# A change to a kernel

A Trainium2 kernel in raw Bass. Each change is traced through the code before it is run; then its result is given, and at the end why.

## The inputs

From the reference program:

~~~python
D_MODEL = 2048
BATCH = 1
SEQ = 256
DEPTH = 1
CHUNK = 64
N_MIXERS = 4
CONV_KERNEL = 31
LN_EPS = 1e-5
RWKV_HEAD_DIM = 64
RWKV_HEADS = D_MODEL // RWKV_HEAD_DIM
DECAY_LORA = 96
AAA_LORA = 96
GATE_LORA = 256
GN_EPS = 64e-5
SHORT_KERNEL = 3
FOX_HEAD_DIM = 128
FOX_HEADS = D_MODEL // FOX_HEAD_DIM
Q_BLOCK = 128
D_FF = 4 * D_MODEL
RMS_EPS = 1e-6
HEAD_DIM = 128
N_GDN_HEADS = 8
N_MOBA_HEADS = 8
GDN_WIDTH = N_GDN_HEADS * HEAD_DIM
MOBA_WIDTH = N_MOBA_HEADS * HEAD_DIM
MIX_WIDTH = GDN_WIDTH + MOBA_WIDTH
IN_PROJ_WIDTH = 4 * GDN_WIDTH + 2 * N_GDN_HEADS + 3 * MOBA_WIDTH
GDN_CONV = 4
GDN_CHUNK = 64
MOBA_BLOCK = 256
MOBA_TOPK = 3
MOBA_Q_CHUNK = 64
REL_BUCKETS = 32
REL_MAX_DIST = 128
MEM_LEN = 256
N_XATTN_HEADS = 4
XATTN_WIDTH = N_XATTN_HEADS * HEAD_DIM
D_FF_2 = 5632
FFN_CONV = 3
EPS = 1e-6
NEG = -1e30
_drawn_inputs = setup_inputs
def setup_inputs(seed=0):
    out = dict(first_inputs(seed))
    for name, value in second_inputs(seed + 1).items():
        if name != "x":
            out[name + "_2"] = value
    return out
def setup_inputs(seed=0):
    import zlib
    import numpy as np
    out = dict(_drawn_inputs(seed))
    spreads = {}
    factors = {'norm1_g': 3.925,
     'norm2_g': 2.963,
     'cc_b_in': 3.185,
     'cc_ln_g': 3.297,
     'cc_ln_b': 3.362,
     'mix_norm_g_2': 3.254,
     'gdn_norm_g_2': 8.0,
     'moba_norm_g_2': 4.376,
     'xattn_norm_g_2': 8.0,
     'mem_norm_g_2': 8.0,
     'ffn_norm_g_2': 12.363,
     'ffn_conv_b_2': 18.167,
     'final_norm_g_2': 7.895}
    for name, (base, spread) in spreads.items():
        noise = np.random.default_rng([zlib.crc32(name.encode()), seed]).standard_normal(out[name].shape)
        drawn = base * np.exp(spread * noise) if base else spread * noise
        out[name] = __import__('jax').numpy.asarray(drawn.astype(out[name].dtype))
    for name, factor in factors.items():
        out[name] = (out[name] * factor).astype(out[name].dtype)
    return out
~~~

## The kernel

This version passes the check below. Parts that the changes do not touch are left out, as marked.

~~~python
from contextlib import ExitStack
import numpy as np
import concourse.bass as bass
from concourse import mybir
F32 = mybir.dt.float32
F32R = mybir.dt.float32r
ALU = mybir.AluOpType
ACT = mybir.ActivationFunctionType
AX = mybir.AxisListType
P = 128
T = 256
TT = T // P
D = 2048
KT = D // P
COLS = 512
CT = COLS // P
# ... lines 17 to 29 left out
CHUNK = 64
# ... lines 31 to 39 left out
def rel_buckets(distance):
    max_exact = BUCKETS // 2
    nf = np.maximum(distance, 1).astype(np.float32)
# ... lines 43 to 49 stand in the diff
    same = (i // CHUNK) == (j // CHUNK)
    out = {
        "identity": i == j,
        "ones": np.ones((P, P), bool),
        "cumsum": same & (i <= j),
        "same_chunk": same,
# ... lines 56 to 66 stand in the diff
    hot = (rel_buckets(np.maximum(distance, 0))[None, :] == np.arange(BUCKETS)[:, None]).astype(np.float32)
    neg = np.where(distance >= 0, 0, NEG).astype(np.float32)
    return hot, np.broadcast_to(neg, (NM, BIAS_W)).copy()
# ... lines 70 to 75 left out
    at, n = {}, 0
    for name, tiles in VECTORS:
        at[name] = n
        n += tiles
    for name, tiles, taps in FILTERS:
        at[name] = n
# ... lines 82 to 84 left out
class Signal:
    def __init__(self, handle, step=1):
        self.handle, self.step, self.count, self.values, self.rehearsing = handle, step, 0, {}, True
    def mark(self, *key):
        self.count += self.step
        if key:
            self.values[key] = self.count
        return self.handle, self.step
    def note(self, *key):
        self.values[key] = self.count
    def at(self, *key):
        if self.rehearsing:
            return self.handle, self.values.get(key, 1)
        return self.handle, self.values[key]
# ... lines 99 to 106 left out
        before = self.holder.get(i)
        self.holder[i], self.place[key] = key, i
        return self.buffers[i], self.given.get(before, [])
    def at(self, *key):
        return self.buffers[self.place.get(key, 0)]
    def give(self, key, *signals):
        self.given[key] = [s.last() for s in signals]
class Threads:
# ... lines 115 to 120 left out
    def step(self):
        for work in list(self.live):
# ... lines 123 to 139 left out
    def __init__(self, hi, lo, both=None):
        self.hi, self.lo, self.both = hi, lo, both
# ... lines 142 to 164 left out
STRIP = P // CT
EARLY = KT // SLOT_K * 2
WARM = 5
WIDE_K = SLOT_K * COLS // PAIR
class Kernel:
    def __init__(self, nc, stack, dram):
        self.nc, self.stack, self.dram = nc, stack, dram
        self.signals = []
        self.pe_done, self.act_done, self.dve_done, self.pool_done = (
            self.new_signal(n) for n in ("pe_done", "act_done", "dve_done", "pool_done"))
# ... lines 175 to 183 left out
        self.rings = [self.acc, self.bank, self.sq, self.tmp, self.gate, self.glu, self.ffn_pad, self.ffn_gate] = [
            Ring(b) for b in (self.acc_buf, self.bank_buf, self.sq_buf, self.tmp_buf, self.gate_buf, self.glu_buf,
                              self.ffn_pad_buf, self.ffn_gate_buf)]
        self.rewind()
    def new_signal(self, name, step=1):
        self.signals.append(Signal(self.stack.enter_context(self.nc.semaphore(name)), step))
# ... lines 190 to 192 left out
    def psum(self, name, shape):
        return self.stack.enter_context(self.nc.psum_tensor(name, shape, F32))[:]
    def col(self, name, i, n=1):
# ... lines 196 to 201 stand in the diff
            self.normed = self.sbuf("h_plain", [P, KT, T], F32, early)
        self.h = side_by_side(self.sbuf("h_operand", [P, KT, 2, T], F32R))
        self.mem_k = self.sbuf("mem_k", [P, NX, T])
# ... lines 205 to 212 left out
        self.sq_buf = [self.sbuf("squares", [P, CT, T])]
        self.tmp_buf = [self.sbuf(f"scratch{i}", [P, CT, T]) for i in range(2)]
        self.square_sum = [b.rearrange("p k t -> p (k t)") for b in self.tmp_buf]
        rows = self.sbuf("rows", [P, 2, T])
        self.row = {norm: rows[:, i % 2, :] for i, norm in enumerate(NORMS)}
        self.double_gain = self.sbuf("double_gain", [P, KT])
        self.mask = self.sbuf("masks", [P, len(MASKS), P])
# ... lines 220 to 236 left out
        first, second = (b.rearrange("p k t -> p (k t)") for b in self.tmp_buf)
# ... lines 238 to 259 left out
        by_token = lambda x: x.rearrange("p k t -> p (k t)").rearrange("p (t h n) -> p t h n", t=TT, h=CT)
        self.v_beta = self.o = [by_token(x[:, 3]) for x in self.inputs]
        self.z_tok = [by_token(z) for z in self.z]
# ... lines 263 to 272 stand in the diff
        self.cross_q = self.inputs[0][:, 0]
        self.cross_e = [x.rearrange("p k t -> p (k t)") for x in (*(self.inputs[1][:, 1 + i] for i in range(3)), self.inputs[0][:, 1])]
# ... lines 275 to 292 left out
    def plan(self):
        d = self.dram
        self.parts, self.slots, self.on_pool, self.order = [], {}, [], {}
        def product(key, name, col, pool, k0=0, n=D):
            first = len(self.parts)
# ... lines 298 to 301 left out
        def wide(key, name, col, k0=0, n=D, in_turn=False):
            steps, rows = [], range(k0, k0 + n, WIDE_K * P)
# ... lines 304 to 310 left out
        for b in range(D // PAIR):
            first = len(self.parts)
# ... lines 313 to 356 left out
def by_head(bank):
    return bank.rearrange("p (h n) -> p h n", h=CT)
def four(mask):
    return mask.unsqueeze(1).broadcast_to([P, CT, P])
def cut(t):
    return slice(t * P, (t + 1) * P)
# ... lines 363 to 383 left out
def act_hi(k, act, i):
# ... lines 385 to 389 left out
    act.activation(k.w_hi[i % SPLIT], raw_of(k, i), ACT.Copy).then_inc(*k.act_done.mark("w_hi", i))
def dve_lo(k, dve, i):
# ... lines 392 to 394 left out
    dve.tensor_tensor(k.w_lo[i % SPLIT], raw_of(k, i), k.w_hi[i % SPLIT].bitcast(F32), ALU.subtract).then_inc(
        *k.dve_done.mark("w_lo", i))
def pool_lo(k, pool, i):
# ... lines 398 to 400 left out
    pool.tensor_tensor(k.w_lo[i % SPLIT], k.w_raw[i % RAW], k.w_hi[i % SPLIT].bitcast(F32), ALU.subtract).then_inc(
        *k.pool_done.mark("w_lo", i))
def pe_product(k, pe, key, x, ready, tokens_out=False, k_tiles=range(KT), held=None, opening=True, closing=True,
# ... lines 404 to 410 left out
    for s, i in enumerate(k.slots[key]):
        hi, lo = k.w_hi[i % SPLIT], k.w_lo[i % SPLIT]
        pe.wait_ge(*k.lo_done(i))
        for part in range(TT if tokens_out else CT):
            for kk in range(SLOT_K):
# ... lines 416 to 428 left out
                for j, (stationary, moving) in enumerate(triples):
                    first = opening and n_k == 0 and j == 0
# ... lines 431 to 436 left out
def pe_plain_product(k, pe, key, x, ready, tokens_out=False, every=CT):
# ... lines 438 to 440 left out
    for s, i in enumerate(k.slots[key]):
        w = k.w_raw[i % RAW]
        pe.wait_ge(*k.w_landed[i % RAW].at(i))
        for part in range(TT if tokens_out else CT):
            for kk in range(SLOT_K):
# ... lines 446 to 449 left out
                first, final = kt == 0, kt == KT - 1
# ... lines 451 to 502 left out
    sums = psum.rearrange("p (k a t) -> p k a t", a=2, t=T)
    return sums[:, :, 0, :], sums[:, :, 1, :]
def act_first_row(k, act, out, key, half):
    act.wait_ge(*k.pe_done.at(*key, half))
    act.activation(out, two_rows(k.acc.at(*key, half))[0], ACT.Copy).then_inc(*k.act_done.mark("first row", *key, half))
def dve_second_row(k, dve, out, key, half):
    dve.wait_ge(*k.act_done.at("first row", *key, half))
    dve.tensor_tensor(out, out, two_rows(k.acc.at(*key, half))[1], ALU.add).then_inc(*k.dve_done.mark("rows added", *key, half))
    k.acc.give((*key, half), k.dve_done)
def dve_wide_residual(k, dve, key, b, half, before):
# ... lines 513 to 516 left out
    for n, row in enumerate(two_rows(k.acc.at(*key, half))):
        if n:
            dve.wait_ge(*k.dve_done.last())
        dve.tensor_tensor(x, x, row, ALU.add).then_inc(*k.dve_done.mark("added", *key, half))
# ... lines 521 to 538 left out
def act_part(k, act, x, g, n, src, made, name):
    act.wait_ge(*made)
    act.activation(x.hi[:, g * CT:g * CT + n, :], src, ACT.Copy).then_inc(*k.act_done.mark("hi", name, g))
def dve_part(k, dve, x, g, n, src, name):
    hi = x.hi[:, g * CT:g * CT + n, :]
    dve.wait_ge(*k.act_done.at("hi", name, g))
    dve.tensor_tensor(x.lo[:, g * CT:g * CT + n, :], src, hi.bitcast(F32), ALU.subtract).then_inc(
        *k.dve_done.mark("lo", name, g))
def act_pair(k, act, x, n, src, made, name):
    act.wait_ge(*made)
    act.activation(x.hi[:, n * PT:(n + 1) * PT, :], src, ACT.Copy).then_inc(*k.act_done.mark("hi", name, n))
def dve_pair(k, dve, x, n, src, name):
    hi = x.hi[:, n * PT:(n + 1) * PT, :]
    dve.wait_ge(*k.act_done.at("hi", name, n))
    dve.tensor_tensor(x.lo[:, n * PT:(n + 1) * PT, :], src, hi.bitcast(F32), ALU.subtract).then_inc(*k.dve_done.mark("lo", name, n))
def act_squares(k, act, name, g, src, made, gain=None, into=0):
# ... lines 555 to 580 left out
            dve.tensor_tensor(out[:, 0:n], out[:, 0:n], out[:, n:2 * n], ALU.add).then_inc(*k.dve_done.mark("sums", name))
def pe_total(k, pe, norm):
    bank, free = k.bank.take("total", norm)
# ... lines 584 to 600 left out
        done = dve.scalar_tensor_tensor(out=out[:, t, :], in0=src[:, t, :], scalar=k.col(gain, g * CT + t), in1=k.row[norm],
                                        op0=ALU.mult, op1=ALU.mult)
# ... lines 603 to 622 left out
def dve_residual(k, dve, key, b, acc, before, bias=None):
# ... lines 624 to 629 left out
        done = dve.tensor_tensor(x, x, y, ALU.add)
# ... lines 631 to 636 left out
def tiles_of(b, half):
    first = b * CT + (half or 0) * PT
# ... lines 639 to 644 left out
        done = act.activation(x.hi[:, n, :], k.x[:, n, :], ACT.Copy, scale=gain_column(k, gain, n))
# ... lines 646 to 650 left out
        done = dve.scalar_tensor_tensor(out=x.lo[:, n, :], in0=k.x[:, n, :], scalar=gain_column(k, gain, n),
                                        in1=x.hi[:, n, :].bitcast(F32), op0=ALU.mult, op1=ALU.subtract)
# ... lines 653 to 658 left out
def dve_prepare_then_squares(k, dve, norm, b, gain, x):
    def work():
# ... lines 661 to 673 left out
        tiles = slice(n * PT, (n + 1) * PT)
# ... lines 675 to 682 left out
        tiles = slice(g * CT, (g + 1) * CT)
# ... lines 684 to 691 left out
    bank, free = k.bank.take("total", norm)
# ... lines 693 to 708 left out
def pe_conformer(k, pe):
# ... lines 710 to 715 left out
        bank, free = k.bank.take("mem column")
# ... lines 717 to 725 left out
        bank, free = k.bank.take("bias rows")
# ... lines 727 to 733 left out
    def add_to_mean(b):
        bank = k.bank.at("mean")
        pe.wait_ge(*k.dve_done.at("u", b))
        pe.wait_ge(*k.dve_done.at("u", b + 1))
        for n in range(CT):
            t, rows = b * PT + n, slice(n * STRIP, (n + 1) * STRIP)
# ... lines 740 to 758 left out
        bank, free = k.bank.take("variance")
# ... lines 760 to 783 left out
def act_conformer(k, act):
# ... lines 785 to 826 left out
        columns = k.bank.at("mem column")[:, 0:T].rearrange("p (t n) -> p t n", t=TT)[:, :, 0]
# ... lines 828 to 830 left out
    def gates(b):
# ... lines 832 to 840 left out
        for t in range(PT):
            src = psum[:, t * T:(t + 1) * T] if b else g[:, t, :]
# ... lines 843 to 898 left out
def dve_conformer(k, dve):
    dve.memset(k.mean, 0.0).then_inc(*k.dve_done.mark("zeros"))
    for bank in k.bank_buf:
# ... lines 902 to 922 left out
    def convolve(b):
        src = k.glu.at(b)
# ... lines 925 to 1016 left out
    def low(b):
# ... lines 1018 to 1020 left out
        dve.tensor_tensor(k.conv_operand.lo[:, part, :], k.u[:, part, :], hi, ALU.subtract).then_inc(
# ... lines 1022 to 1029 left out
    dve.wait_ge(*k.bias_stored.at("one row"))
    def add(b):
        before = [k.act_done.at("squares", "norm1", b), k.x_landed[PT * b].at(0), k.x_landed[PT * b + 1].at(0)]
# ... lines 1033 to 1092 left out
def dve_mlp(k, dve):
    def scale(c, b, half):
# ... lines 1095 to 1097 left out
        dve.wait_ge(*k.dve_done.at("rows added", "w1", c, b, half))
# ... lines 1099 to 1108 left out
    def add(c, b, half):
        before = [k.dve_done.at("added", "w2", c - 1, b, half)] if c else [k.act_done.at("squares", "norm2", b)]
# ... lines 1111 to 1127 left out
    bank, free = k.bank.take("total", "mix_norm")
# ... lines 1129 to 1132 left out
        done = pe.matmul(bank[:, n * T:(n + 1) * T], k.m("ones"), k.square_sum[n][:, 0:T], start=True, stop=True)
# ... lines 1134 to 1155 left out
    dve.tensor_tensor(r2, r2, r1, ALU.mult).then_inc(*k.dve_done.mark("row", "mix_norm"))
# ... lines 1157 to 1164 left out
def pe_gates(k, pe):
# ... lines 1166 to 1168 left out
    bank, free = k.bank.take("token column")
# ... lines 1170 to 1173 left out
        done = pe.transpose(bank[:, cut(t)], k.row["mix_norm"][:, cut(t)], k.m("identity"))
    done.then_inc(*k.pe_done.mark("token column"))
    yield
    bank, free = k.bank.take("b and a")
    for f in free:
        pe.wait_ge(*f)
    pe.wait_ge(*k.pool_done.at("w_ba padded"))
# ... lines 1181 to 1190 left out
    bank, free = k.bank.take("b and a turned")
    for f in free:
        pe.wait_ge(*f)
    pe.wait_ge(*k.act_done.at("b and a rows"))
    for t in range(TT):
        done = pe.transpose(bank[:, t * n:(t + 1) * n], k.ba_rows[:, cut(t)], k.m("identity")[0:n, 0:n])
# ... lines 1197 to 1201 left out
    bank, free = k.bank.take("sums of g")
# ... lines 1203 to 1211 left out
    for odd, at in ((0, bank[:, NCH * NG:]), (1, ends)):
# ... lines 1213 to 1217 left out
def act_gates(k, act):
    n = 2 * NG
    act.wait_ge(*k.landed["w_ba"].at(0))
    act.activation(k.w_ba_hi[:, 0:KT * n], k.w_ba, ACT.Copy).then_inc(*k.act_done.mark("w_ba_hi"))
    act.wait_ge(*k.landed["heads"].at(0))
# ... lines 1223 to 1227 left out
    columns = k.bank.at("token column")[:, 0:T].rearrange("p (t n) -> p t n", t=TT)[:, :, 0]
    act.activation(k.token_col, columns, ACT.Copy).then_inc(*k.act_done.mark("token column"))
# ... lines 1230 to 1232 left out
    act.activation(k.ba_rows, k.bank.at("b and a")[0:n, 0:T], ACT.Copy).then_inc(*k.act_done.mark("b and a rows"))
# ... lines 1234 to 1250 left out
    act.activation(ab, ab, ACT.Ln, bias=k.m("ones")[:, 0:1]).then_inc(*k.act_done.mark("softplus log"))
# ... lines 1252 to 1256 left out
    for odd, src in ((0, k.bank.at("sums of g")[:, NCH * NG:]), (1, k.bank.at("ends of odd chunks"))):
        act.activation(k.ends[:, :, odd, :], src[:, 0:TT * NG].rearrange("p (t n) -> p t n", t=TT), ACT.Exp).then_inc(
# ... lines 1259 to 1264 left out
def dve_gates(k, dve):
# ... lines 1266 to 1268 left out
    dve.tensor_tensor(k.w_ba_lo[:, 0:KT * n], k.w_ba, k.w_ba_hi[:, 0:KT * n].bitcast(F32), ALU.subtract).then_inc(
# ... lines 1270 to 1274 left out
    dve.wait_ge(*k.landed["heads"].at(0))
    dve.tensor_tensor(e, k.ba[:, :, NG:2 * NG], wide(k.dt_bias), ALU.add).then_inc(*k.dve_done.mark("a plus bias"))
    dve.wait_ge(*k.act_done.at("beta exp"))
    dve.tensor_scalar(k.beta, k.beta, 1.0, None, ALU.add).then_inc(*k.dve_done.mark())
# ... lines 1279 to 1281 left out
    dve.scalar_tensor_tensor(out=sp, in0=e, scalar=0.0, in1=ab, op0=ALU.max, op1=ALU.add).then_inc(*k.dve_done.mark())
# ... lines 1283 to 1289 left out
    bank = k.bank.at("sums of g")
# ... lines 1291 to 1295 left out
    dve.wait_ge(*k.dve_done.last())
    dve.tensor_tensor(k.k_decay, whole, k.cum, ALU.subtract).then_inc(*k.dve_done.mark("k_decay log"))
# ... lines 1298 to 1312 stand in the diff
            pe.wait_ge(*f)
        return bank
    yield
    bank = open_bank("sums of squares", g)
    for n, name in enumerate("qk"):
        pe.wait_ge(*k.act_done.at("squares", name, g))
        for h in heads:
            done = pe.matmul(bank[h * STRIP:(h + 1) * STRIP, n * T:(n + 1) * T], k.m("ones")[:, 0:STRIP], k.qk_squares[n][:, h, :],
# ... lines 1321 to 1323 left out
    bank = open_bank("sums turned", g)
    pe.wait_ge(*k.act_done.at("rows of sums", g))
    for n in range(2 * TT):
        done = pe.transpose(bank[:, cut(n)], k.sums_by_row[:, cut(n)], k.m("identity"))
    done.then_inc(*k.pe_done.mark("sums turned", g))
    yield
    for t in range(TT):
        bank = open_bank("rows", g, t)
# ... lines 1332 to 1334 left out
        done.then_inc(*k.pe_done.mark("rows", g, t))
    yield
    for t in range(TT):
        bank = open_bank("kk", g, t)
        for h, r in in_halves:
            keys = kt[:, h, cut(t)][:, r]
            done = pe.matmul(by_head(bank)[r, h, r], keys, keys, start=True, stop=True)
        done.then_inc(*k.pe_done.mark("kk", g, t))
        bank = open_bank("qk", g, t)
        for h, r in in_halves:
            done = pe.matmul(by_head(bank)[r, h, r], qt[:, h, cut(t)][:, r], kt[:, h, cut(t)][:, r], start=True, stop=True)
# ... lines 1346 to 1356 stand in the diff
            done = pe.transpose(bank[:, cut(h)], k.qk_t[t][:, h, :], k.m("identity"))
        done.then_inc(*k.pe_done.mark("qk turned", g, t))
        yield
    for t in range(TT):
        bank = open_bank("k turned", g, t)
        for h in heads:
# ... lines 1363 to 1394 stand in the diff
        done.then_inc(*k.pe_done.mark("v", g, t))
        bank = open_bank("w", g, t)
        pe.wait_ge(*k.act_done.at("kb", g, t))
        for h in heads:
            done = pe.matmul(bank[:, cut(h)], k.kb[:, t, h, :], k.u_t[t][:, h, :], start=True, stop=True)
        done.then_inc(*k.pe_done.mark("w", g, t))
    yield
    def carried(c):
        t, r, bank = c // TT, half_of(c), open_bank("carried", g, c)
# ... lines 1404 to 1409 left out
        bank = k.bank.at("inter", g, t) if c == 3 else open_bank("inter", g, t)
# ... lines 1411 to 1421 left out
        bank = open_bank("grown", g, c)
# ... lines 1423 to 1430 left out
    def intra(t):
        bank = open_bank("intra", g, t)
        pe.wait_ge(*k.dve_done.at("v new", g, 2 * t + 1))
        pe.wait_ge(*k.act_done.at("qk turned", g, t))
# ... lines 1435 to 1454 left out
def act_delta(k, act, g):
    heads = range(CT)
# ... lines 1457 to 1465 left out
    act.activation(k.sums_by_row, k.bank.at("sums of squares", g), ACT.Copy).then_inc(*k.act_done.mark("rows of sums", g))
    k.bank.give(("sums of squares", g), k.act_done)
    act.wait_ge(*k.dve_done.at("g"))
    for t in range(TT):
        for h in heads:
            c = g * CT + h
            act.activation(k.u_t[t][:, h, :], k.m("cumsum"), ACT.Copy, scale=k.g[:, t, c:c + 1]).then_inc(
                *k.act_done.mark("g by column", g, t))
    yield
    bank = k.bank.at("sums turned", g).rearrange("p (n t h r) -> p n t h r", n=2, t=TT, h=CT)
# ... lines 1476 to 1483 left out
    for t in range(TT):
        d = k.decay[t]
        act.wait_ge(*k.dve_done.at("decay log", g, t))
        for h in heads:
            act.activation(d[:, h, :], d[:, h, :], ACT.Exp, bias=k.cum[:, t, g * CT + h:g * CT + h + 1]).then_inc(
                *k.act_done.mark("decay", g, t))
    yield
# ... lines 1491 to 1499 stand in the diff
        yield
    for t in range(TT):
        bank = k.bank.at("k turned", g, t)
        act.wait_ge(*k.pe_done.at("k turned", g, t))
        act.wait_ge(*k.dve_done.at("factors", g))
        for h in heads:
            c = g * CT + h
            act.activation(k.kb[:, t, h, :], bank[:, cut(h)], ACT.Copy, scale=k.beta_decay[:, t, c:c + 1]).then_inc(
                *k.act_done.mark("kb", g, t))
        for h in heads:
            c = g * CT + h
            act.activation(k.kd[:, t, h, :], bank[:, cut(h)], ACT.Copy, scale=k.k_decay[:, t, c:c + 1]).then_inc(
                *k.act_done.mark("kd", g, t))
# ... lines 1513 to 1524 stand in the diff
        act.wait_ge(*k.pe_done.at("v", g, t))
        act.activation(k.a[t], by_head(k.bank.at("v", g, t)), ACT.Copy).then_inc(*k.act_done.mark("v", g, t))
        k.bank.give(("v", g, t), k.act_done)
        act.wait_ge(*k.pe_done.at("w", g, t))
        act.activation(k.a_t[t], by_head(k.bank.at("w", g, t)), ACT.Copy).then_inc(*k.act_done.mark("w", g, t))
        k.bank.give(("w", g, t), k.act_done)
    yield
    def inter(t):
        bank, rows = k.bank.at("inter", g, t), slice(0, P) if t else slice(CHUNK, P)
        act.wait_ge(*k.pe_done.at("inter", g, 2 * t + 1))
        for h in heads:
            c = g * CT + h
            act.activation(k.o[g][rows, t, h, :], bank[rows, cut(h)], ACT.Copy, scale=k.grown[rows, t, c:c + 1]).then_inc(
# ... lines 1538 to 1548 left out
    for t in range(TT):
        act.wait_ge(*k.dve_done.at("o", g, t))
        for h in heads:
            c = g * CT + h
            act.activation(k.decay[t][:, h, :], k.o[g][:, t, h, :], ACT.Square, accum_out=k.o_small[:, 0, t, c:c + 1]).then_inc(
# ... lines 1554 to 1559 left out
    act.activation(root, root, ACT.Exp, scale=-0.5).then_inc(*k.act_done.mark("o roots", g))
    yield
    yield
# ... lines 1563 to 1574 stand in the diff
    dve.wait_ge(*k.act_done.at("logs", g))
    dve.tensor_scalar(k.half_log[:, :, hs], k.logs[:, 1, :, hs], 0.5, None, ALU.mult).then_inc(*k.dve_done.mark("half log", g))
    unit_q, unit_k = k.unit[:, 0, :, hs], k.unit[:, 1, :, hs]
    dve.wait_ge(*k.dve_done.at("half log", g))
    for t in range(TT):
        dve.wait_ge(*k.act_done.at("g by column", g, t))
        for h in heads:
            c = g * CT + h
            u = k.u_t[t][:, h, :]
            done = dve.scalar_tensor_tensor(out=u, in0=k.m("identity"), scalar=k.half_log[:, t, c:c + 1], in1=u, op0=ALU.mult,
# ... lines 1585 to 1593 left out
    for t in range(TT):
        dve.wait_ge(*k.pe_done.at("rows", g, t))
        dve.tensor_tensor(k.decay[t], four(k.m("causal_neg")), by_head(k.bank.at("rows", g, t)), ALU.subtract).then_inc(
# ... lines 1597 to 1599 left out
    for t in range(TT):
        bank = k.bank.at("kk", g, t)
        dve.wait_ge(*k.pe_done.at("kk", g, t))
        dve.wait_ge(*k.pe_done.at("sums turned", g))
        dve.wait_ge(*k.act_done.at("decay", g, t))
        for h in heads:
            c = g * CT + h
            done = dve.scalar_tensor_tensor(out=k.a[t][:, h, :], in0=bank[:, cut(h)], scalar=k.beta_unit[:, t, c:c + 1],
                                            in1=k.decay[t][:, h, :], op0=ALU.mult, op1=ALU.mult)
        done.then_inc(*k.dve_done.mark("a", g, t))
        k.bank.give(("kk", g, t), k.dve_done)
# ... lines 1611 to 1643 stand in the diff
        t, r = c // TT, half_of(c)
        v = k.a[t]
        dve.wait_ge(*k.pe_done.at("carried", g, c))
        dve.wait_ge(*k.act_done.at("v", g, t))
        dve.tensor_tensor(v[r], v[r], by_head(k.bank.at("carried", g, c))[r], ALU.subtract).then_inc(*k.dve_done.mark("v new", g, c))
        k.bank.give(("carried", g, c), k.dve_done)
    def grow(c):
        t, bank = c // TT, k.bank.at("grown", g, c)
        dve.wait_ge(*k.pe_done.at("grown", g, c))
        if c == 0:
            dve.tensor_copy(state_of(k, c), by_head(bank)).then_inc(*k.dve_done.mark("state", g, c))
# ... lines 1655 to 1662 left out
    def out(t):
        o, bank = k.o[g][:, t], by_head(k.bank.at("intra", g, t))
        dve.wait_ge(*k.pe_done.at("intra", g, t))
        dve.wait_ge(*k.act_done.at("inter", g, t))
        if t == 0:
            first, rest = slice(0, CHUNK), slice(CHUNK, P)
            dve.tensor_copy(o[first], bank[first]).then_inc(*k.dve_done.mark())
            dve.tensor_tensor(o[rest], o[rest], bank[rest], ALU.add).then_inc(*k.dve_done.mark("o", g, t))
        else:
            dve.tensor_tensor(o, o, bank, ALU.add).then_inc(*k.dve_done.mark("o", g, t))
# ... lines 1673 to 1697 left out
    for t in range(TT):
        factor = k.o_small[:, 0, t, hs].unsqueeze(2).broadcast_to([P, CT, HD])
        done = dve.tensor_tensor(k.o[g][:, t], k.o[g][:, t], factor, ALU.mult)
    done.then_inc(*k.dve_done.mark("normed o", g))
    yield
    yield
# ... lines 1704 to 1716 stand in the diff
def pe_turn(k, pe, name, g, src, ready):
    for half in range(2):
        bank, free = k.bank.take(name, g, half)
# ... lines 1720 to 1722 left out
        for n in range(CT):
            h, t = half * 2 + n // TT, n % TT
            done = pe.transpose(bank[:, cut(n)], src(t, h), k.m("identity"))
# ... lines 1726 to 1732 left out
def pe_moba(k, pe, h):
# ... lines 1734 to 1736 left out
    blocks = [(0, 0, 0), (1, 0, P), (1, 1, 2 * P)]
    def open_bank(*key):
        bank, free = k.bank.take(*key)
        for f in free:
            pe.wait_ge(*f)
        return bank
    bank = open_bank("moba", "scores", h)
# ... lines 1744 to 1746 left out
        done = pe.matmul(bank[:, t * P:t * P + (t + 1) * P], q[:, cut(t)], keys[:, 0:(t + 1) * P], start=True, stop=True)
# ... lines 1748 to 1751 left out
    bank = open_bank("moba", "turned", h)
    pe.wait_ge(*k.act_done.at("moba", "exp", h))
    for i, (t, n, at) in enumerate(blocks):
        done = pe.transpose(bank[:, cut(i)], e[:, at:at + P], k.m("identity"))
    done.then_inc(*k.pe_done.mark("moba", "turned", h))
    yield
    bank = open_bank("moba", "out", h)
    pe.wait_ge(*k.act_done.at("moba", "turned", h))
    pe.wait_ge(*k.act_done.at("moba", 4 + g))
    for i, (t, n, at) in enumerate(blocks):
        done = pe.matmul(bank[:, cut(t)], p_t[:, cut(i)], k.v_own[:, n, own], start=n == 0, stop=n == t)
    done.then_inc(*k.pe_done.mark("moba", "out", h))
    yield
def act_moba(k, act, h):
# ... lines 1766 to 1776 left out
    act.activation(p_t[:, 0:3 * P], k.bank.at("moba", "turned", h)[:, 0:3 * P], ACT.Copy).then_inc(*k.act_done.mark("moba", "turned", h))
    k.bank.give(("moba", "turned", h), k.act_done)
    yield
    bank = k.bank.at("moba", "out", h)
    act.wait_ge(*k.pe_done.at("moba", "out", h))
    act.activation(k.mq[g][:, h % CT, :], bank[:, 0:T], ACT.Copy).then_inc(*k.act_done.mark())
    for t in range(TT):
        act.activation(e[:, cut(t)], bank[:, cut(t)], ACT.Square, accum_out=small[:, 2, t:t + 1]).then_inc(
# ... lines 1785 to 1787 left out
def dve_moba(k, dve, h):
    e, small, bias = k.moba_e[h % 3][:, 0:512], k.moba_small[:, h], k.bias_sb[:, h, :]
    src = k.bank.at("moba", "scores", h)
# ... lines 1791 to 1796 left out
    for t in range(TT):
        seg = slice(t * P, t * P + (t + 1) * P)
        dve.scalar_tensor_tensor(out=e[:, seg], in0=src[:, seg], scalar=HD ** -0.5, in1=bias[:, (1 - t) * P:T], op0=ALU.mult,
                                 op1=ALU.add).then_inc(*k.dve_done.mark("moba", "biased", h))
# ... lines 1801 to 1828 left out
def dve_moba_norm(k, dve, g):
# ... lines 1830 to 1834 left out
    dve.scalar_tensor_tensor(out=root, in0=root, scalar=HD * 1e-6, in1=squares, op0=ALU.mult, op1=ALU.add).then_inc(
        *k.dve_done.mark("moba sums", g))
    dve.wait_ge(*k.act_done.at("moba roots", g))
    rows = k.mq[g].rearrange("p h (t n) -> p (h t) n", t=TT)
    factor = root.rearrange("p h t -> p (h t)").unsqueeze(2).broadcast_to([P, CT * TT, HD])
    dve.tensor_tensor(rows, rows, factor, ALU.mult).then_inc(*k.dve_done.mark("moba normed", g))
# ... lines 1841 to 1845 left out
def in_turn(heads, depth, then=None):
    waiting, live = list(heads), []
# ... lines 1848 to 1868 left out
    yield from counted(in_turn([head(h) for h in range(CT)], 3))
    yield from counted(norm(0))
    yield from counted(idle(max(0, SECOND_HEADS_AT - steps)))
    yield from counted(in_turn([head(h) for h in range(CT, NM)], 3, norm(1)))
# ... lines 1873 to 1909 left out
def act_mixer(k, act):
    d = k.dram
    def start():
# ... lines 1913 to 1916 left out
        act.dma_start(k.dt_bias, d["dt_bias"].partition_broadcast(P)).then_inc(*k.landed["heads"].mark(0))
        act.dma_start(k.a_log, d["a_log"].partition_broadcast(P)).then_inc(*k.landed["heads"].mark(0))
# ... lines 1919 to 1941 left out
    def copy_tokens(b):
# ... lines 1943 to 1945 left out
        for t in range(TT):
            act.activation(half[:, t, :], psum[:, t * COLS:(t + 1) * COLS], ACT.Copy, scale=k.token_col[:, t:t + 1]).then_inc(
# ... lines 1948 to 1982 left out
def dve_mixer(k, dve):
# ... lines 1984 to 1987 left out
    def taps(g, part, out):
        for j in range(GDN_K):
            for t in range(CT):
                w = k.col("gdn_conv_w_2", (part * NG + g * CT + t) * GDN_K + j)
                tap = k.pad[:, t, j:j + T]
                if j == 0:
                    dve.wait_ge(*k.dve_done.at("padded", g, part))
                    if t == 0 and g == 0 and part == 0:
                        dve.wait_ge(*k.pool_done.at("pad zeros"))
# ... lines 1997 to 2025 left out
    def add(b):
# ... lines 2027 to 2044 left out
def pool_mixer(k, pool):
    pool_wide_product(k, pool, ("w2", N_MLP - 1, CT - 1))
    def zeros():
        pool.wait_ge(*k.pe_done.at("w2", N_MLP - 1, CT - 1))
        pool.wait_ge(*k.dve_done.at("mlp over"))
        pool.wait_ge(*k.landed["more masks"].at(0))
        pool.memset(k.pad[:, :, 0:GDN_K - 1], 0.0).then_inc(*k.pool_done.mark("pad zeros"))
        for w in (k.w_ba_hi, k.w_ba_lo):
            pool.memset(w[:, KT * 2 * NG:].bitcast(F32), 0.0).then_inc(*k.pool_done.mark("w_ba padded"))
# ... lines 2054 to 2063 left out
def pe_cross(k, pe):
    def open_bank(*key):
        bank, free = k.bank.take(*key)
        for f in free:
            pe.wait_ge(*f)
        return bank
    def scores(h):
        bank = open_bank("cross", "scores", h)
# ... lines 2072 to 2076 left out
        bank = open_bank("cross", "turned", h)
# ... lines 2078 to 2084 left out
        bank = open_bank("cross", "out", h)
# ... lines 2086 to 2096 left out
        bank = open_bank("cross column")
# ... lines 2098 to 2147 left out
        columns = k.bank.at("cross column")[:, 0:T].rearrange("p (t n) -> p t n", t=TT)[:, :, 0]
        act.activation(k.cross_col, columns, ACT.Copy, scale=HD ** -0.5).then_inc(*k.act_done.mark("cross column"))
# ... lines 2150 to 2182 left out
def dve_cross(k, dve):
# ... lines 2184 to 2191 left out
    def maxima(h):
        src, neg_max = k.bank.at("cross", "scores", h), k.cross_small[:, h, 0, :]
# ... lines 2194 to 2202 left out
    def shares(h):
        e, total, inv = k.cross_e[h], k.cross_small[:, h, 1, :], k.cross_small[:, h, 2, :]
# ... lines 2205 to 2267 left out
    bank, free = k.bank.take("total", "final2")
# ... lines 2269 to 2275 left out
        done = pe.matmul(bank[:, 0:T], k.m("ones"), k.tmp_buf[1][:, t, :], start=False, stop=t == CT - 1, skip_group_check=True)
# ... lines 2277 to 2340 left out
def dve_ffn(k, dve):
# ... lines 2342 to 2382 left out
    def add(p, b, half):
# ... lines 2384 to 2407 left out
    for n in range(KT // PT):
        pair = k.x[:, n * PT:(n + 1) * PT, :]
# ... lines 2410 to 2509 left out
~~~

## The check

Each version is built for the chip and then run in the instruction-level simulator with its race detector on. The run must end, and the outputs must be finite and agree with the reference within bounds. A version can fail by a data race, a semaphore race, a deadlock, NaN or inf, wrong values, a read of memory that it has not written, or a refusal by the build. The simulator fills memory that was never written with NaN and refuses most reads of bytes that still belong to an earlier tile.

## Change 1, to the kernel above

~~~diff
--- before.py
+++ after.py
@@ -43,7 +43,9 @@
     large = max_exact + (np.log(nf / np.float32(max_exact)) / np.float32(np.log(128 / max_exact))
                          * np.float32(BUCKETS - max_exact)).astype(np.int32)
     return np.where(distance < max_exact, distance, np.minimum(large, BUCKETS - 1))
-MASKS = ["identity", "ones", "cumsum", "same_chunk", "causal_neg", "merge1"] + [f"merge{n}_t" for n in range(1, 7)]
+BLOCK = 32
+MASKS = ["identity", "ones", "cumsum", "same_chunk", "causal_neg", "blocks_1", "blocks_2"]
+BLOCK_MASKS = ["identity", "merge1"] + [f"merge{n}_t" for n in range(1, 6)]
 BIAS_W = 384
 def masks():
     i, j = np.arange(P)[:, None], np.arange(P)[None, :]
@@ -56,11 +58,14 @@
     }
     out = {k: v.astype(np.float32) for k, v in out.items()}
     out["causal_neg"] = np.where(same & (i >= j), 0, NEG).astype(np.float32)
-    for n in range(1, 7):
+    i, j = i[:BLOCK], j[:, :BLOCK]
+    blocks = [i == j]
+    for n in range(1, 6):
         m = ((i >> n) == (j >> n)) & (((i >> (n - 1)) & 1) == 1) & (((j >> (n - 1)) & 1) == 0)
-        if n == 1:
-            out["merge1"] = m.astype(np.float32)
-        out[f"merge{n}_t"] = m.T.astype(np.float32)
+        blocks += [m, m.T] if n == 1 else [m.T]
+    blocks = np.concatenate(blocks + [np.zeros((BLOCK, BLOCK), bool)], axis=1).astype(np.float32)
+    for n in range(2):
+        out[f"blocks_{n + 1}"] = np.tile(blocks[:, n * P:(n + 1) * P], (P // BLOCK, 1))
     return np.stack([out[k] for k in MASKS], axis=1)
 def bucket_rows():
     distance = 255 - np.arange(BIAS_W)
@@ -196,6 +201,10 @@
         return self.cols[:, COL[name] + i:COL[name] + i + n]
     def m(self, name):
         return self.mask[:, MASKS.index(name), :]
+    def block_mask(self, name):
+        n = BLOCK_MASKS.index(name)
+        at = n * BLOCK % P
+        return self.m(f"blocks_{n * BLOCK // P + 1}")[:, at:at + BLOCK]
     def buffers(self):
         self.x = self.sbuf("x_residual", [P, KT, T])
         with ExitStack() as early:
@@ -263,10 +272,13 @@
         self.mq, self.mk = self.q_t, self.k_t
         self.decay, self.a, self.a_t, self.u_t, self.qk_t = ([self.work[:, n, t] for t in range(TT)] for n in range(5))
         flat = lambda n: self.work[:, n].rearrange("p t h n -> p (t h n)")
+        by_block = lambda x: x.rearrange("p (s t h n) -> p s t h n", t=TT, h=CT, n=BLOCK)
+        self.inv_u = by_block(flat(0)[:, 0:CT * P])
+        self.y = by_block(flat(0)[:, CT * P:CT * P + CT * P // 2])
         self.sums_by_row = flat(1)[:, 0:2 * T]
         self.qk_squares = [flat(n).rearrange("p (h t) -> p h t", h=CT) for n in (1, 2)]
-        off = self.sq_buf[0].rearrange("p k t -> p (k t)").rearrange("p (t h n) -> p t h n", t=TT, h=CT)
-        self.off = [off[:, t] for t in range(TT)]
+        off = self.sq_buf[0].rearrange("p k t -> p (k t)")
+        self.a_blocks, self.off = by_block(off[:, 0:CT * P]), by_block(off[:, CT * P:CT * P + CT * P // 2])
         self.kb, self.kd = (by_token(b) for b in self.tmp_buf)
         self.bias_sb = self.work[:, 0:2].rearrange("p a t h n -> p (a t h n)").rearrange("p (h j) -> p h j", h=NM)
         self.moba_e = [flat(2), flat(3), flat(4)]
@@ -1298,15 +1310,23 @@
     k.bank.give(("sums of g",), k.dve_done)
     yield
 LEVELS = range(2, 7)
+BLOCKS = [slice(i * BLOCK, (i + 1) * BLOCK) for i in range(P // BLOCK)]
 HALVES = [slice(0, CHUNK), slice(CHUNK, P)]
 def state_of(k, c):
     return k.u_t[0] if c % 2 else k.state
+def by_block(bank):
+    return bank.rearrange("p (s t h n) -> p s t h n", s=2, t=TT, h=CT)
+def in_all(mask, n):
+    return mask.unsqueeze(1).broadcast_to([P, n, BLOCK])
 def half_of(c):
     return slice((c % TT) * CHUNK, (c % TT + 1) * CHUNK)
 def pe_delta(k, pe, g):
     qt, kt, vb = k.q_t[g], k.k_t[g], k.v_beta[g]
     heads = range(CT)
     in_halves = [(h, r) for h in heads for r in HALVES]
+    in_blocks = [(t, h, r) for t in range(TT) for h in heads for r in BLOCKS]
+    pairs = [(BLOCKS[0], BLOCKS[1]), (BLOCKS[2], BLOCKS[3])]
+    in_pairs = [(t, h, *pair) for t in range(TT) for h in heads for pair in pairs]
     def open_bank(*key):
         bank, free = k.bank.take(*key)
         for f in free:
@@ -1346,11 +1366,16 @@
         done.then_inc(*k.pe_done.mark("qk", g, t))
         yield
     for t in range(TT):
-        bank = open_bank("a turned", g, t)
-        pe.wait_ge(*k.dve_done.at("a", g, t))
-        for h in heads:
-            done = pe.transpose(bank[:, cut(h)], k.a[t][:, h, :], k.m("identity"))
-        done.then_inc(*k.pe_done.mark("a turned", g, t))
+        if t:
+            bank = by_block(open_bank("a turned", g))
+            pe.wait_ge(*k.dve_done.at("a", g, 0))
+            pe.wait_ge(*k.dve_done.at("a", g, 1))
+            for j, h, r in in_blocks:
+                pe.matmul(bank[r, 0, j, h, :], k.a[j][r, h, r], k.m("identity")[r, r], start=True, stop=True)
+            for j, h, first, second in in_pairs:
+                done = pe.matmul(bank[first, 1, j, h, :], k.a[j][second, h, first], k.m("identity")[second, second], start=True,
+                                 stop=True)
+            done.then_inc(*k.pe_done.mark("a turned", g))
         bank = open_bank("qk turned", g, t)
         pe.wait_ge(*k.dve_done.at("qk", g, t))
         for h in heads:
@@ -1363,32 +1388,36 @@
             done = pe.transpose(bank[:, cut(h)], kt[:, h, cut(t)], k.m("identity"))
         done.then_inc(*k.pe_done.mark("k turned", g, t))
     yield
+    inv_u, y = k.inv_u, k.y[:, 0]
     for n in LEVELS:
-        for t in range(TT):
-            bank = open_bank("y", g, n, t)
-            pe.wait_ge(*k.pool_done.at("off", g, n, t))
-            pe.wait_ge(*k.dve_done.at("inv", g, n - 1, t))
-            for h, r in in_halves:
-                done = pe.matmul(by_head(bank)[r, h, r], k.off[t][r, h, r], k.decay[t][r, h, r], start=True, stop=True)
-            done.then_inc(*k.pe_done.mark("y", g, n, t))
-        yield
-        for t in range(TT):
-            u, y = k.u_t[t], k.a[t]
-            pe.wait_ge(*k.act_done.at("y", g, n, t))
-            pe.wait_ge(*k.dve_done.at("u", g, n - 1, t))
-            if n < 6:
-                bank = open_bank("inv step", g, n, t)
-                for h, r in in_halves:
-                    done = pe.matmul(by_head(bank)[r, h, r], u[r, h, r], y[r, h, r], start=True, stop=True)
-                done.then_inc(*k.pe_done.mark("inv step", g, n, t))
-            bank = open_bank("u step", g, n, t)
-            for h, r in in_halves:
-                done = pe.matmul(by_head(bank)[r, h, r], y[r, h, r], u[r, h, r], start=True, stop=True)
-            done.then_inc(*k.pe_done.mark("u step", g, n, t))
+        bank = by_block(open_bank("y", g, n))
+        pe.wait_ge(*k.dve_done.at("inv", g, n - 1))
+        if n < 6:
+            pe.wait_ge(*k.pool_done.at("off", g, n))
+            for t, h, r in in_blocks:
+                done = pe.matmul(bank[r, 0, t, h, :], k.off[r, 0, t, h, :], inv_u[r, 0, t, h, :], start=True, stop=True)
+        else:
+            for t, h, first, second in in_pairs:
+                done = pe.matmul(bank[second, 0, t, h, :], k.a_blocks[first, 1, t, h, :], inv_u[first, 0, t, h, :], start=True,
+                                 stop=True)
+        done.then_inc(*k.pe_done.mark("y", g, n))
+        yield
+        bank = by_block(open_bank("step", g, n))
+        pe.wait_ge(*k.act_done.at("y", g, n))
+        pe.wait_ge(*k.dve_done.at("u", g, n - 1))
+        if n < 6:
+            for t, h, r in in_blocks:
+                pe.matmul(bank[r, 0, t, h, :], inv_u[r, 1, t, h, :], y[r, t, h, :], start=True, stop=True)
+            for t, h, r in in_blocks:
+                done = pe.matmul(bank[r, 1, t, h, :], y[r, t, h, :], inv_u[r, 1, t, h, :], start=True, stop=True)
+        else:
+            for t, h, first, second in in_pairs:
+                done = pe.matmul(bank[first, 1, t, h, :], y[second, t, h, :], k.u_t[t][second, h, second], start=True, stop=True)
+        done.then_inc(*k.pe_done.mark("step", g, n))
         yield
     for t in range(TT):
         bank = open_bank("v", g, t)
-        pe.wait_ge(*k.dve_done.at("u", g, 6, t))
+        pe.wait_ge(*k.dve_done.at("u", g, 6))
         pe.wait_ge(*k.act_done.at("v turned", g))
         for h in heads:
             done = pe.matmul(bank[:, cut(h)], k.u_t[t][:, h, :], vb[:, t, h, :], start=True, stop=True)
@@ -1491,9 +1520,10 @@
     yield
     yield
     for t in range(TT):
-        act.wait_ge(*k.pe_done.at("a turned", g, t))
-        act.activation(k.a_t[t], by_head(k.bank.at("a turned", g, t)), ACT.Copy).then_inc(*k.act_done.mark("a turned", g, t))
-        k.bank.give(("a turned", g, t), k.act_done)
+        if t:
+            act.wait_ge(*k.pe_done.at("a turned", g))
+            act.activation(k.a_blocks, by_block(k.bank.at("a turned", g)), ACT.Copy).then_inc(*k.act_done.mark("a turned", g))
+            k.bank.give(("a turned", g), k.act_done)
         act.wait_ge(*k.pe_done.at("qk turned", g, t))
         act.activation(k.qk_t[t], by_head(k.bank.at("qk turned", g, t)), ACT.Copy).then_inc(*k.act_done.mark("qk turned", g, t))
         k.bank.give(("qk turned", g, t), k.act_done)
@@ -1513,12 +1543,11 @@
         k.bank.give(("k turned", g, t), k.act_done)
     yield
     for n in LEVELS:
-        for t in range(TT):
-            act.wait_ge(*k.pe_done.at("y", g, n, t))
-            if n > 2:
-                act.wait_ge(*k.pe_done.at("u step", g, n - 1, t))
-            act.activation(k.a[t], by_head(k.bank.at("y", g, n, t)), ACT.Copy).then_inc(*k.act_done.mark("y", g, n, t))
-            k.bank.give(("y", g, n, t), k.act_done)
+        act.wait_ge(*k.pe_done.at("y", g, n))
+        if n > 2:
+            act.wait_ge(*k.pe_done.at("step", g, n - 1))
+        act.activation(k.y, by_block(k.bank.at("y", g, n))[:, 0:1], ACT.Copy).then_inc(*k.act_done.mark("y", g, n))
+        k.bank.give(("y", g, n), k.act_done)
         yield
         yield
     for t in range(TT):
@@ -1563,12 +1592,6 @@
 def dve_delta(k, dve, g):
     heads = range(CT)
     hs = slice(g * CT, (g + 1) * CT)
-    def first(t, src, mask, out, name):
-        dve.wait_ge(*k.dve_done.at("qk", g, t))
-        dve.tensor_tensor(out[t], src[t], four(k.m(mask)), ALU.mult).then_inc(*k.dve_done.mark("one below", name, g, t))
-        dve.wait_ge(*k.dve_done.at("one below", name, g, t))
-        dve.scalar_tensor_tensor(out=out[t], in0=out[t], scalar=-1.0, in1=four(k.m("identity")), op0=ALU.mult, op1=ALU.add).then_inc(
-            *k.dve_done.mark(name, g, 1, t))
     yield
     yield
     dve.wait_ge(*k.act_done.at("gates"))
@@ -1611,33 +1634,43 @@
         dve.wait_ge(*k.pe_done.at("qk", g, t))
         dve.tensor_tensor(k.qk_t[t], by_head(k.bank.at("qk", g, t)), k.decay[t], ALU.mult).then_inc(*k.dve_done.mark("qk", g, t))
         k.bank.give(("qk", g, t), k.dve_done)
-        if t:
-            first(0, k.a, "merge1", k.decay, "inv")
-        yield
-    first(1, k.a, "merge1", k.decay, "inv")
-    yield
-    dve.wait_ge(*k.act_done.at("a turned", g, 0))
-    first(0, k.a_t, "merge1_t", k.u_t, "u")
-    yield
-    dve.wait_ge(*k.act_done.at("a turned", g, 1))
-    first(1, k.a_t, "merge1_t", k.u_t, "u")
+        yield
+    inv, u = (k.inv_u[:, n] for n in range(2))
+    flat = lambda x: x.rearrange("p t h n -> p (t h) n")
+    a, u_full = k.work[:, 1], k.work[:, 3]
+    dve.wait_ge(*k.dve_done.at("qk", g, 1))
+    for r in BLOCKS:
+        mask = k.block_mask("merge1")[r].unsqueeze(1).unsqueeze(1).broadcast_to([BLOCK, TT, CT, BLOCK])
+        dve.tensor_tensor(inv[r], a[r, :, :, r], mask, ALU.mult).then_inc(*k.dve_done.mark("one below", "inv", g))
+    yield
+    yield
+    dve.wait_ge(*k.act_done.at("a turned", g))
+    dve.tensor_tensor(flat(u), flat(k.a_blocks[:, 0]), in_all(k.block_mask("merge1_t"), TT * CT), ALU.mult).then_inc(
+        *k.dve_done.mark("one below", "u", g))
+    dve.wait_ge(*k.dve_done.at("one below", "u", g))
+    both = k.inv_u.rearrange("p s t h n -> p (s t h) n")
+    dve.scalar_tensor_tensor(out=both, in0=both, scalar=-1.0, in1=in_all(k.block_mask("identity"), 2 * TT * CT), op0=ALU.mult,
+                             op1=ALU.add).then_inc(*k.dve_done.mark("u", g, 1))
+    k.dve_done.note("inv", g, 1)
     yield
     for n in LEVELS:
         yield
-        for t in range(TT):
-            inv, u = k.decay[t], k.u_t[t]
-            if n < 6:
-                dve.wait_ge(*k.pe_done.at("inv step", g, n, t))
-                dve.wait_ge(*k.dve_done.at("inv", g, n - 1, t))
-                dve.tensor_tensor(inv, inv, by_head(k.bank.at("inv step", g, n, t)), ALU.subtract).then_inc(
-                    *k.dve_done.mark("inv", g, n, t))
-                k.bank.give(("inv step", g, n, t), k.dve_done)
-            dve.wait_ge(*k.pe_done.at("u step", g, n, t))
-            dve.wait_ge(*k.dve_done.at("u", g, n - 1, t))
-            for r in HALVES:
-                dve.tensor_tensor(u[r, :, r], u[r, :, r], by_head(k.bank.at("u step", g, n, t))[r, :, r], ALU.subtract).then_inc(
-                    *k.dve_done.mark("u", g, n, t))
-            k.bank.give(("u step", g, n, t), k.dve_done)
+        bank = by_block(k.bank.at("step", g, n))
+        dve.wait_ge(*k.pe_done.at("step", g, n))
+        dve.wait_ge(*k.dve_done.at("u", g, n - 1))
+        if n < 5:
+            dve.tensor_tensor(k.inv_u, k.inv_u, bank, ALU.subtract).then_inc(*k.dve_done.mark("u", g, n))
+            k.dve_done.note("inv", g, n)
+        elif n == 5:
+            dve.tensor_tensor(inv, inv, bank[:, 0], ALU.subtract).then_inc(*k.dve_done.mark("inv", g, n))
+            dve.wait_ge(*k.pool_done.at("u zeros", g))
+            for r in BLOCKS:
+                dve.tensor_tensor(u_full[r, :, :, r], u[r], bank[r, 1], ALU.subtract).then_inc(*k.dve_done.mark("u", g, n))
+        else:
+            for first, second in ((BLOCKS[0], BLOCKS[1]), (BLOCKS[2], BLOCKS[3])):
+                dve.tensor_scalar(u_full[first, :, :, second], bank[first, 1], -1.0, None, ALU.mult).then_inc(
+                    *k.dve_done.mark("u", g, n))
+        k.bank.give(("step", g, n), k.dve_done)
         yield
     yield
     def v_new(c):
@@ -1704,13 +1737,16 @@
 def pool_delta(k, pool, g):
     yield from idle(7)
     for n in LEVELS:
-        for t in range(TT):
-            pool.wait_ge(*k.act_done.at("a turned", g, t))
+        if n == 2:
+            pool.wait_ge(*k.pe_done.at("rows", g, TT - 1))
+            pool.memset(k.work[:, 3], 0.0).then_inc(*k.pool_done.mark("u zeros", g))
+            pool.wait_ge(*k.act_done.at("a turned", g))
+        if n < 6:
             if n > 2:
-                pool.wait_ge(*k.pe_done.at("y", g, n - 1, t))
-            elif g:
-                pool.wait_ge(*k.pe_done.at("y", 0, 6, t))
-            pool.tensor_tensor(k.off[t], k.a_t[t], four(k.m(f"merge{n}_t")), ALU.mult).then_inc(*k.pool_done.mark("off", g, n, t))
+                pool.wait_ge(*k.pe_done.at("y", g, n - 1))
+            flat = lambda x: x.rearrange("p t h n -> p (t h) n")
+            pool.tensor_tensor(flat(k.off[:, 0]), flat(k.a_blocks[:, 0]), in_all(k.block_mask(f"merge{n}_t"), TT * CT),
+                               ALU.mult).then_inc(*k.pool_done.mark("off", g, n))
         yield
         yield
     yield from idle(DELTA_STEPS - 17)
~~~

### Trace

1. The hunks in order.
   - Masks: `BLOCK = 32`; `MASKS` goes from 12 to 7 entries; `blocks_1/2` hold eight 32-column masks, read through `block_mask`.
   - Buffers: `inv_u` and `y` are views of `work[:, 0]` (decay); `a_blocks` and `off` are views of `sq_buf[0]`.
   - Helpers: `BLOCKS`, `by_block`, `in_all`, `in_blocks`, `in_pairs`.
   - PE: one "a turned" bank per group, one "y" and one "step" bank per level, made of 32x32 matmuls.
   - ACT: one "a turned" copy, and one "y" copy per level.
   - DVE: the first step works on blocks; levels 2–4 update `inv_u`; level 5 puts u into `work[:, 3]`; level 6 adds the off-diagonal block.
   - Pool: a memset of `work[:, 3]`, and "off" once per level below 6.

2. Do the mask columns match their names? For n=1 the list grows by `[m, m.T]`, for n=2..5 by `[m.T]`. With the identity that is 1+2+4=7 blocks, plus one of zeros: 8·32=256 columns, cut into two of 128. `BLOCK_MASKS` gives identity 0, merge1 1, merge1_t 2, up to merge5_t 6. Index 6 gives `6*32//128+1=2`, column 192%128=64, which is right. Rows are tiled four times, so each quadrant has its copy. `i, j` are cut only after `causal_neg`.

3. Do the views fit? `work[:, 0]` flat is 2·4·128=1024 columns. `inv_u` takes 0:512 (s=2, 256 each), `y` 512:768 with s=1. `sq_buf` is 4·256=1024 columns: `a_blocks` 0:512, `off` 512:768. A bank has 512 fp32, the same s,t,h,n split. No overlap and no new allocation.

4. Is decay overwritten too early? DVE writes `inv[r]` after `dve.wait_ge(*k.dve_done.at("qk", g, 1))`. The decay readers, "a" and "qk", are DVE instructions earlier on the same counter. ACT writes `y` after PE "y" n=2, which waits for `("inv", g, 1)`, later still. Closed by these waits.

5. Is the block algebra right for n=2..5? `bank[r,0]` of "a turned" is a[r,r]^T. Off is that times merge_t, so y = off^T @ inv = A_off·inv. Step 0 is u^T y = inv·A_off·inv, step 1 is y^T u, its transpose. Both are subtracted from `inv_u` in matching s positions. The start `-1*one_below + identity` covers 2·2·4=16 blocks, and `u` and `inv` are fully written first: four `inv[r]` quadrants, and `flat(u)` on all partitions.

6. Level 6, pair (0:32, 32:64). `a_blocks[first,1]` = A21^T, so y[second] = A21·inv11. The step gives y^T·u22 = (inv22·A21·inv11)^T in rows first, and DVE writes minus this at `u_full[first, :, :, second]`. That is the upper block of the transposed inverse. inv after level 5 comes from `mark("inv", g, n)`, and u22 from the four "u" marks of level 5. PE waits for `("u", g, 5)`, the last of them.

7. Who zeroes the rest of `u_t`? Pool memsets `work[:, 3]` after `pe_done.at("rows", g, 1)`, the matmuls that read the earlier `u_t` contents. DVE waits for "u zeros" before the level 5 writes, and its level 6 writes follow in its queue. In group 1 the previous `u_t` readers, v, w and the carried state, precede rows of group 1 on PE, and matmuls complete in program order by the Trainium skill's TensorE page. The memset is therefore after them, and after the ACT and DVE writes that rows waited for. No stale off-diagonal value survives.

8. The removed Pool wait `pe_done.at("y", 0, 6, t)`: does `off` of group 1 race? Pool at n=2 waits for ACT "a turned" of group 1, which waits for PE "a turned" of group 1, after all PE "y" of group 0 in PE order. For n=3..5 it waits for y n-1. Likewise ACT's rewrite of `a_blocks` follows PE y 6 of group 0. Pool's own reads of `a_blocks` at n=5 were waited for by PE y 5. The transitive chain holds.

9. Unwritten PSUM: ACT copies the whole "a turned" bank, but `bank[second, 1]` gets no matmul; "y" at n=6 leaves `bank[first, 0]` alone. Does garbage reach a result? `a_blocks[second,1]` has no reader: level 6 takes `a_blocks[first, 1]`. `y[first]` at n=6 has no reader either. The banks are visited by DVE in `for bank in k.bank_buf:` right after the zeros memset; its body is left out. The old y copy also read off-diagonal parts no matmul of that key wrote, so the bytes have to have been written then as well.

10. WAR on `y` and `inv_u`: ACT's y at n waits for `("step", g, n-1)`; DVE's update waits for `("step", g, n)`, after every PE read of inv, u and y in that level. Level 6 reads `inv_u[first, 0]` and DVE no longer writes it. Closed.

11. PE tile positions. Starts are 0, 32, 64, 96 with K=M=32, allowed by the Trainium skill. In levels, each output quadrant is fed by one row tile: r→r, or first→second, or second→first. In "a turned" quadrant 0 is written from row tile 0 and then from row tile 1 in the same bank. The PSUM page warns that different row tiles in one bank × quadrant can collide. Row tile 0's last write of quadrant 0 is three matmuls before the pair loop, so overlap on the chip cannot be excluded. These are TensorE instructions in one queue at disjoint columns, whose matmuls start and complete in order; between accesses to the same bytes no order is missing. This remains a risk on silicon more than a data race in memory. All use start=True, stop=True, so no bits matter.

12. Operand legality. Broadcast operands have three free dims: `[32, TT, CT, 32]`, or flattened to two. `tensor_tensor(k.inv_u, k.inv_u, bank, ...)` has four free dims, but all are contiguous and equal to one run of 512. Whether the builder merges them is not shown; only contiguous operands were left with four free dims here. DVE's SBUF input pairs start in the same quadrant, and Pool touches SBUF only.

13. Waits and hangs: yields per level remain two on PE, ACT, DVE and Pool; the DVE prelude has five yields before and after. PE takes fewer banks, each given by ACT or DVE ("a turned", "y", "step"). The order rows → memset → a turned → off 2 → y 2 → step 2 → inv 2 has no cycle. `note("inv", g, n)` uses the count of the mark just made.

14. The riskiest access is the Pool memset of `u_t`, closed by the "rows" wait before it and "u zeros" after it. Left open are dim merging on contiguous four-dim operands and the two row tiles per quadrant. Neither shows a sure failure, so the forecast is a pass.

Verdict before the run: it passes the check (chance of passing: 79 in 100).

### Result

The version failed with a data race.

~~~text
PsumBankConflict: PSUM bank conflict (core 0): PE WRITE(small2) and the earlier PE WRITE(small2) both use PSUM bank 6, partitions 0-31, and nothing orders them: the earlier instruction is PE instruction #6365 and engine PE is only synchronized with PE instructions through #6276. PSUM collision: two Tensor Engine matmuls from different row tiles (stationary operands at SBUF partitions 0 and 32, tiling mode 32x32) write the same PSUM bank quadrant (partitions 0-31 and 0-31) without ordering. The PE array runs different row tiles of one tiling mode concurrently; on trn2 this is NRT error 1004 (PSUM_COLLISION) at 4 or more fp32 columns per matmul and silently wrong sums at 1-2 columns.
Prior Instruction I-7456 :  PE Matmult out=[dt.float32@small2_set+224:[[512, 32], [1, 32]]] in=[dt.float32@masks_set:[[896, 32], [1, 32]], dt.float32@delta_work_set+1920:[[5120, 32], [1, 32]]] start_tensor_calc=True stop_tensor_calc=True tile_size=(32, 32) tile_position=(0, 0) 
Current Instruction I-7460 :  PE Matmult out=[dt.float32@small2_set+256:[[512, 32], [1, 32]]] in=[dt.float32@masks_set+28704:[[896, 32], [1, 32]], dt.float32@delta_work_set+164864:[[5120, 32], [1, 32]]] start_tensor_calc=True stop_tensor_calc=True tile_size=(32, 32) tile_position=(32, 0) 
~~~

## Trying a fix

Step 11 found this. Prior I-7456 is the last `in_blocks` write of quadrant 0 (row tile 0, column 224); current I-7460 is the first pair write (row tile 32, column 256), bank 6. A PE wait between the loops must supply the order; levels 2–6 keep one row tile per quadrant.

~~~diff
--- before.py
+++ after.py
@@ -1372,5 +1372,7 @@
             pe.wait_ge(*k.dve_done.at("a", g, 1))
             for j, h, r in in_blocks:
-                pe.matmul(bank[r, 0, j, h, :], k.a[j][r, h, r], k.m("identity")[r, r], start=True, stop=True)
+                done = pe.matmul(bank[r, 0, j, h, :], k.a[j][r, h, r], k.m("identity")[r, r], start=True, stop=True)
+            done.then_inc(*k.pe_done.mark("blocks turned", g))
+            pe.wait_ge(*k.pe_done.at("blocks turned", g))
             for j, h, first, second in in_pairs:
                 done = pe.matmul(bank[first, 1, j, h, :], k.a[j][second, h, first], k.m("identity")[second, second], start=True,
~~~

The last block matmul now signals completion, and matmuls complete in order, so the wait covers every row tile before the first pair matmul. Within the pair loop each quadrant has one row tile. The extra count is taken through `mark`, so later values move with it, and no other engine is needed to release the wait. A fault in the unreached levels, such as a race or an unwritten read, remains the main risk. Chance of passing: 84 in 100.

The patched version passed the check.

The run confirms that one PE wait between the two loops removes the conflict and that no later check fails; the patched version was not run on a chip. The patch cures the fault and keeps the whole change. It gives up the overlap of the last block matmuls with the first pair matmuls. The cause says that a PE wait "must supply the order"; a separate bank for the pair matmuls would also keep the two row tiles apart.

## Why change 1 failed

The rule that decides is the one in the message and in the Trainium skill's PSUM page: different row tiles of one tiling mode may not write one bank quadrant at the same time, disjoint columns or not, and software must order them. Before the change the full 128-row transpose used one row tile, and the 64-row matmuls of the levels wrote the same half that they read. On a chip, overlap at 32 fp32 columns per matmul raises error 1004.

The trace in hindsight. Step 11 went wrong. It found the exact pair and the PSUM page's warning, then dismissed it with "between accesses to the same bytes no order is missing". The conflict is by bank and quadrant, not by bytes. It also leaned on matmuls completing in order, while the same page says row tiles can collide and that software must synchronise them. Its distance is right: three matmuls for the other blocks stand between row tile 0's last write and the pair loop; but that distance orders nothing.

Its sentence that in the levels each output quadrant is fed by one row tile holds within each bank the levels open. Step 14 then listed the fault as open and still forecast a pass. Its other open point, the operands with four free dims, was no fault: the patched version keeps `dve.tensor_tensor(k.inv_u, k.inv_u, bank, ALU.subtract)` and passed.

To carry over. When a change packs matmuls that use only part of the array's rows into one PSUM bank, list for each output quadrant the tiling modes and the start partitions of the stationary operands; writes there from two different row tiles of one tiling mode need an order, one complete before the other starts, or separate banks, even at disjoint columns.
